# A change to a kernel

A Trainium2 kernel in raw Bass. Each change is traced through the code before it is run; then its result is given, and at the end why.

## The inputs

From the reference program:

~~~python
D_MODEL = 1024
BATCH = 1
SEQ = 256
DEPTH = 2
CTX_LEN = 256
GRID_W = 64
Q_BLOCK = 128
ROPE_BASE = 10000.0
NORM_EPS = 1e-6
MLA_HEADS = 8
MLA_NOPE = 64
MLA_ROPE = 32
MLA_V = 64
Q_LORA = 256
KV_LORA = 128
MLA_WIDTH = MLA_HEADS * MLA_V
CONV_CH = 512
CONV_WIDTH = 31
DIFF_HEADS = 4
DIFF_HD = 64
DIFF_WIDTH = DIFF_HEADS * 2 * DIFF_HD
N_BRANCH = 3
IN_SPLITS = (Q_LORA, KV_LORA, MLA_ROPE, 2 * CONV_CH, DIFF_WIDTH, DIFF_WIDTH, DIFF_WIDTH, N_BRANCH * D_MODEL)
IN_COLS = Q_LORA + KV_LORA + MLA_ROPE + 2 * CONV_CH + 3 * DIFF_WIDTH + N_BRANCH * D_MODEL
N_GROUPS = 4
EXPERTS_PER_GROUP = 8
N_EXPERTS = N_GROUPS * EXPERTS_PER_GROUP
TOP_K_IN_GROUP = 2
EXPERT_FF = 256
kernel_name = 'hybrid_mla_conformer_diffattn_hmoe_block'
~~~

The reference program's inputs, by name, type and shape:

~~~text
x: float32 [1, 256, 1024]
c: float32 [1, 1024]
ctx: float32 [1, 256, 1024]
c_ctx: float32 [1024]
w_ada: float32 [2, 1024, 6144]
b_ada: float32 [2, 6144]
norm1_g: float32 [2, 1024]
w_in: float32 [2, 1024, 6048]
q_norm_g: float32 [2, 256]
w_uq: float32 [2, 256, 768]
kv_norm_g: float32 [2, 128]
w_ukv: float32 [2, 128, 1024]
conv_w: float32 [2, 31, 512]
conv_b: float32 [2, 512]
conv_ln_g: float32 [2, 512]
conv_ln_b: float32 [2, 512]
lam_q1: float32 [2, 64]
lam_k1: float32 [2, 64]
lam_q2: float32 [2, 64]
lam_k2: float32 [2, 64]
diff_subln_g: float32 [2, 128]
w_o_mla: float32 [2, 512, 1024]
w_o_conv: float32 [2, 512, 1024]
w_o_diff: float32 [2, 512, 1024]
w_out: float32 [2, 1024, 1024]
norm2_g: float32 [2, 1024]
w_rg: float32 [2, 1024, 4]
b_rg: float32 [2, 4]
w_re: float32 [2, 1024, 32]
b_re: float32 [2, 32]
w_gate: float32 [2, 32, 1024, 256]
w_up: float32 [2, 32, 1024, 256]
w_down: float32 [2, 32, 256, 1024]
final_g: float32 [1024]
~~~

## The kernel

This version passes the check below. Parts that the changes do not touch are left out, as marked.

~~~python
import math
from contextlib import ExitStack
import numpy as np
import concourse.bass as bass
from concourse import mybir
D = 1024
KD = D // 128
SEQ, CTX = 256, 256
T = CTX + SEQ
DEPTH = 2
GRID_W = 64
ROPE_BASE = 10000.0
# ... lines 13 to 18 left out
NE = NG * EG
# ... lines 20 to 25 left out
NADA = 12
OVER = 15
NSLOT = 6
# ... lines 29 to 54 left out
def build(nc, a):
# ... lines 56 to 65 left out
    with ctx:
# ... lines 67 to 79 left out
        lora = grid(arena[:, 24816:26864], 4)
# ... lines 81 to 88 left out
        h2t = grid(arena[:, 24816:26864], 2)
        xs = grid(arena[:, 0:4096], 4)
        con = sb("con", [128, NC])
        vec = grid(sb("vec", [128, 2 * NV])[:, :], 2)
        ones = sb("ones", [128, 128])
        silc = sb("silc", [128, 2 * KD * 2])
        silz = sb("silz", [128, KD * 32])[:, :]
        ada = [grid(sb(f"ada{l}", [128, 96])[:, :], 48) for l in range(2)]
        mod = [grid(sb(f"mod{l}", [128, 3 * KD * 2])[:, :], 3 * KD) for l in range(2)]
        st = sb("st", [128, 16])
        am = sb("am", [128, 96])
        small = sb("small", [128, 16])
        wr = grid(sb("wr", [128, KD * (NG + NE)])[:, :], KD)
        def slot_places(ring_of):
            return ([ring[:, ring_of[1], :], ring[:, ring_of[2], :], arena[:, 12288:16384],
                     ring[:, ring_of[0], :], arena[:, 0:4096], arena[:, 20720:24816]],
                    [arena[:, c:c + 2048] for c in (8192, 18672, 10240, 4096, 6144, 16384)])
        yg = grid(arena[:, 0:8192], 8)
        fing, g2_halves = x[:, 0, :], x[:, 1, 0:512]
        xg = grid(arena[:, 24816:26864], 2)
        yy = grid(arena[:, 26864:27888], 2)
        hid = grid(arena[:, 27888:28400], 2)
        xgt = grid(arena[:, 28400:29424], 2)
        gt = grid(arena[:, 29424:29936], 2)
        hidt = grid(arena[:, 29936:30192], 2)
        rt = sb("routing", [128, 1500])[:, :]
        rat = [0]
        def rtile(n, dt=f32):
            rat[0] += n
            assert rat[0] <= 1500, rat[0]
            t = rt[:, rat[0] - n:rat[0]]
            return t if dt == f32 else t.bitcast(dt)
        rcon = rtile(NRC)
        lg = grid(arena[:, 18432:18576], 4)
        g4 = [grid(arena[:, 18576 + 16 * n_:18592 + 16 * n_], 4) for n_ in range(3)]
        bigs = arena[:, 30448:31472]
        big = [grid(bigs[:, 128 * n_:128 * n_ + 128], 4) for n_ in range(8)]
        col = [rtile(4) for _ in range(10)]
        c32 = [rtile(32) for _ in range(4)]
        rank2, over2, where2 = rtile(8), rtile(8), rtile(8)
        whats = rtile(2 * 4 * 96)
        place = [arena[:, 43760:43760 + 128 * nt_].rearrange("p (m t c) -> p m t c", m=2, t=nt_) for nt_ in (4, 2)]
        what = [whats[:, 0:192 * nt_].rearrange("p (m t n) -> p m t n", m=2, t=nt_) for nt_ in (4, 2)]
        cmp15 = grid(whats[:, 0:OVER * NE], OVER)
        ov15 = rtile(16)
        meta = [rtile(16, i32) for _ in range(2)]
        idx, dest, wslot = rtile(NE // 2, i32), rtile(NE, i32), rtile(NE)
        idx_o, dest_o, wslot_o = rtile(16, i32), rtile(16, i32), rtile(16)
        icol, dcol, wcol = rtile(1, i32), rtile(1, i32), rtile(1)
        PS = [ctx.enter_context(nc.psum_tensor(f"bank{i}", [128, 512], f32)) for i in range(8)]
        WIDE = {"a": (0, 2, 4, 6), "d": (1, 3, 5, 7)}
        NARROW = {"a": (0,), "d": (1,)}
        bank_of = {}
        CAP = [T // 8, SEQ // 8]
        h2d = [nc.dram_tensor(f"h2_{l}", [8 * CAP[l], D], f32).ap() for l in range(2)]
        yd = [nc.dram_tensor(f"y_{l}", [32 * CAP[l], D // 2], f32).ap() for l in range(2)]
        full = {"a": sem("act_tile_full"), "d": sem("dve_tile_full")}
        empty = {"a": sem("act_tile_empty"), "d": sem("dve_tile_empty")}
        number = {"a": {}, "d": {}}
        ring_ready = [sem(f"ring_ready{s}") for s in range(NRING)]
        unit_end = {}
        loaded = sem("inputs_loaded")
        cvec_loaded, ident_loaded, vec_loaded = sem("cvec_loaded"), sem("ident_loaded"), sem("vec_loaded")
        x_loaded = [sem(f"x_loaded{t}") for t in range(4)]
        router_loaded, fing_loaded = sem("router_loaded"), sem("fing_loaded")
        hid_half = sem("hid_half")
        gu_ready = [sem(f"gu_ready{j}") for j in range(NSLOT)]
        wd_ready = [sem(f"wd_ready{j}") for j in range(NSLOT)]
        quarter_ready = [[sem(f"quarter_ready{b}_{q}") for q in range(1, 4)] for b in range(2)]
        passed = sem("waits_passed")
        lam_sums, lam_exps = sem("lam_sums"), sem("lam_exps")
        consts_set = sem("consts_set")
        silc_tanh, silc_ready = sem("silc_tanh"), sem("silc_ready")
        dve_step, pool_step = sem("dve_step"), sem("pool_step")
        out_ready, out_stored = sem("out_ready"), sem("out_stored")
        NAMES = ["scaled", "sq_ready", "ms_ready", "rs_ready", "xn_a", "xn_d", "shifted_a", "shifted_d", "stat_ready", "recip_ready",
                 "conv_v", "conv_sq", "conv_scaled", "conv_act", "conv_out",
                 "rope_part", "rope_pool", "kr_ready", "pool_set", "scores", "scores_max", "exp_ready",
                 "probs_ready", "pt_full", "pt_ready", "pv_full", "attn_out", "merge_part", "yt_ready", "g1_ready",
                 "outw_ready0", "outw_ready1", "resid", "h2_stored0", "h2_stored1", "gexp_in", "gexp", "mask_ready", "rank_full", "chosen_ready", "what_ready", "place_ready",
                 "tables_ready", "over_ready", "over_tables",
                 "xg_ready0", "xg_ready1", "xgt_full", "xgt_ready", "gu_full", "gtanh", "hid_ready", "ht_full", "hidt_ready",
                 "y_full", "y_act", "y_stored0", "y_stored1", "yg_ready0", "yg_ready1", "yg_ready2", "yg_ready3",
                 "ov_w", "ov_icol", "ov_xg", "ov_pe", "ov_act", "ov_dve", "ov_stored"]
        LAYER0 = {"mask_ready": 4, "rank_full": 1, "chosen_ready": 1, "gexp_in": 1, "gexp": 1, "what_ready": 1, "tables_ready": 2, "over_ready": 1, "over_tables": 1,
                  "scaled": 1, "place_ready": 2, "kr_ready": 1, "g1_ready": 1, "conv_v": 1, "outw_ready0": 16, "outw_ready1": 16,
                  "h2_stored0": 32, "h2_stored1": 32, "gtanh": 33, "ht_full": 33, "hidt_ready": 33, "rope_part": 3, "rope_pool": 3, "pool_set": 2, "merge_part": 8, "yt_ready": 8, "conv_sq": 4, "conv_scaled": 4}
        both = {n: sem(n) for n in LAYER0}
        S = [{n: both[n] if n in LAYER0 else sem(f"{n}_{l}") for n in NAMES} for l in range(DEPTH)]
        def seen(l, name, n):
            return n + l * LAYER0[name]
        def dprob(u):
            return P[:, 2 * (u % 2):2 * (u % 2) + 2, :]
        def attn_units(l):
            tiles = range(0 if l == 0 else 2, 4)
            seen = [CTX if t < CTX // 128 else T for t in range(4)]
            return ([(2 * p + j, t, seen[t]) for p in range(HA // 2) for t in tiles for j in range(2)],
                    [(i, t, seen[t]) for i in range(HD) for t in tiles])
        GATES, ALL = KD * KD, KD * KD + 4 * KD
        MERGE = (1, 0, 2)
        def merge_range(l, g):
            if l == 0:
                n = [3, 3, 2] * 8 + [4] * 8 + [8] * 8 + [4] * 8
            else:
                n = [4] * 14 + [8, 12, 20] + [16] * 4 + [12, 12, 8]
            return sum(n[:g]), sum(n[:g + 1])
        def merge_done(l, r0, r1):
            done = []
            for r_ in range(r0, r1):
                b, r = divmod(r_, ALL)
                if r < GATES and r % KD == KD - 1:
                    done.append(("gate", b, r // KD))
                if r >= GATES and r % 4 == 3:
                    done.append(("branch", b, (r - GATES) // 4))
                for at, unit_, after in ((GATES // 2, "mg", 0), (GATES, "mg", 1), (ALL, "mo", 0)):
                    if r == at - 1:
                        done.append(("ada", 0, (f"mg{2 * b + after}" if unit_ == "mg" else f"mo{b}", l, 0)))
                    if (r_ - KD) % ALL == at - 1 and r_ >= KD:
                        b_ = (r_ - KD) // ALL
                        done.append(("adaT", 0, (f"mg{2 * b_ + after}" if unit_ == "mg" else f"mo{b_}", l, 0)))
            return done
        def loads_of_slot(l, e):
            return e // NSLOT + 1 + l * len(range(e % NSLOT, NB[0], NSLOT))
        def wait_apart(eng, sm, value):
            eng.wait_ge(sm, value)
            eng.sem_inc(passed, 1)
        def con_at(n):
            return con[:, CON[n][0]:CON[n][1]]
        def vec_at(l, n):
            return vec[:, l, VEC[n][0]:VEC[n][1]]
        def rcon_at(n):
            return rcon[:, RCON[n][0]:RCON[n][1]]
        ident = con_at("ident")
        units = [("ada", 0, u) for u in range(4)]
        more = [("ada", 0, u) for u in range(4, NADA)] + [("ada", 1, u) for u in range(NADA)]
        for l in range(DEPTH):
            for kind, i in (("glu", 0), ("lora", 0), ("glu", 1), ("dq", 0), ("ukv", 0), ("dk", 0), ("dv", 0), ("mg0", 0), ("mg1", 0),
                            ("mo0", 0), ("mg2", 0), ("mg3", 0), ("mo1", 0), ("mg4", 0), ("mo2", 0), ("mg5", 0)):
                units.append((kind, l, i))
                if kind not in ("mg0", "mg1", "mg4", "mo2"):
                    units += more[:1]
                    del more[:1]
            if l == 0:
                units_of_0 = len(units)
        assert not more
        unit_no = {u: i for i, u in enumerate(units)}
        first_of_layer1 = unit_no[("glu", 1, 0)]
        ring_of = [[(n_ - 3 + i_) % NRING for i_ in range(3)] for n_ in (units_of_0, len(units))]
        def ada_behind(key):
            n = 0 if key is None else unit_no[key] + 1
            out_ = []
            while n < len(units) and units[n][0] == "ada":
                out_.append(n)
                n += 1
            return out_
        def ada_tmp(n):
            before = [k_[0] for k_ in units[:n] if k_[0] != "ada"]
            if not before or before[-1] in ("lora", "glu"):
                return ka[:, n % 4, :]
            return PT[:, 1, :] if before[-1] in ("dq", "ukv", "dk", "dv") else lora[:, 2, :]
        block = ctx.enter_context(nc.Block())
        @block.tensor
        def _(pe):
            made = {}
            pools = dict(WIDE)
            newest = {}
            def begin(b, name):
                n = len(number[b]) + 1
                made["a"], made["d"] = int(b == "a"), int(b == "d")
                assert (name not in number[b])
                number[b][name] = n
                bank = pools[b][n % len(pools[b])]
                if bank in newest:
                    pe.wait_ge(empty[b], newest[bank])
                newest[bank] = n
                bank_of[name] = PS[bank]
                return PS[bank]
            def all_empty():
                for b in "ad":
                    pe.wait_ge(empty[b], len(number[b]))
            def end(b, ins):
                ins.then_inc(full[b], 1)
            def unit(key):
                n = unit_no[key]
                pe.wait_ge(ring_ready[n % NRING], 16 * (n // NRING + 1))
                return ring[:, n % NRING, :]
            def mm(out, w, rhs, start, stop):
                return nc.tensor.matmul(out, w, rhs, start=start, stop=stop)
            def ada_units(after):
                for n in ada_behind(after):
                    ada_unit(units[n])
            def ada_unit(key):
                _, la, u = key
# ... lines 282 to 291 left out
            def busy_next(b, n):
                bank = pools[b][(len(number[b]) + 1) % len(pools[b])]
                if bank in newest:
                    pe.wait_ge(empty[b], newest[bank])
                keep_busy(PS[bank], n)
            def ada_turn(n):
                _, la, u = units[n]
# ... lines 299 to 322 left out
            def turn_x(l, kind, q, t, src=None):
                s = S[l]
                src = xn[:, t % 2, :] if src is None else src
                for half, ready in ((0, "xn_a"), (1, "xn_d")):
                    pe.wait_ge(s[ready], q + 1)
                    ps = begin("ad"[half], (kind, l, t, half))
# ... lines 329 to 332 left out
            def spread_rows(l, kind, src, c0, tokens):
                for v in tokens:
                    for half in range(2):
                        ps = begin("a", (kind, l, v, half))
# ... lines 337 to 346 left out
            ada_unit(units[0])
            turn_x(0, "n1", 2, 2, xs[:, 2, :])
            ada_unit(units[1])
# ... lines 350 to 352 left out
            ada_unit(units[2])
            ada_turn(1)
            busy_next("a", 7)
            ada_unit(units[3])
# ... lines 357 to 359 left out
            for l in range(DEPTH):
# ... lines 361 to 372 left out
                def glu_tiles(j):
                    w = unit(("glu", l, j))[:, 0:4096].rearrange("p (k n m) -> p k n m", k=KD, n=4)
                    for i in range(2):
                        column_tile("a", ("gluG", l, 2 * j + i), lambda k: w[:, k, 2 * i + 1, :], q0, 128, KD, h,
                                    shifted=l == 0 and i == j == 0)
                        if i == 0 and j == 1:
                            ada_finish(("lora", l, 0))
# ... lines 380 to 386 left out
                w = grid(unit(("lora", l, 0))[:, 0:KD * LW], KD)
                for i, (c0, cols, qq) in enumerate(((0, 128, q0), (128, 128, q0), (256, 128, 0))):
# ... lines 389 to 391 left out
                    column_tile("a", ("lora", l, i), lambda k: w[:, k, c0:c0 + cols], qq, cols, KD, h)
                    if i == 0:
                        ada_finish(("glu", l, 0))
                ps = begin("a", ("lora", l, 3))
# ... lines 396 to 399 left out
                used(("lora", l, 0))
                ada_units(("lora", l, 0))
                glu_tiles(1)
                pe.wait_ge(empty["a"], number["a"][("lora", l, 3)])
# ... lines 404 to 418 left out
                for i in range(6):
                    column_tile("a", ("uq", l, i), lambda k: wq[:, k, 128 * i:128 * i + 128], q0, 128, 2, lora)
                    if i == 0:
                        ada_finish(("dq", l, 0))
                for i in range(4):
                    column_tile("a", ("uk", l, i), lambda k: wkv[:, 128 * i:128 * i + 128], 0, 128, 1, lora[:, 2:3])
                for t in range(4):
                    ps = begin("a", ("uv", l, t))
                    end("a", mm(ps[:, :], lora[:, 2, t * 128:t * 128 + 128], wkv[:, 512:1024], True, True))
# ... lines 428 to 444 left out
                used(("dv", l, 0), "a")
                ada_units(("dv", l, 0))
                ada_finish(("dv", l, 0))
                def conv_norm(u):
                    if u == 0:
                        pe.wait_ge(s["conv_v"], seen(l, "conv_v", 1))
                        sums(("lnM", l), [cv[:, c, q0:T] for c in range(CT)], "d")
                    elif u == 5:
                        pe.wait_ge(s["conv_sq"], seen(l, "conv_sq", CT))
                        sums(("lnV", l), [lora[:, c, q0:T] for c in range(CT)])
                def gate_step(b, c, k):
                    if c % 4 == 0 and k == 0:
                        unit((f"mg{2 * b + c // 4}", l, 0))
                    if k == 0:
                        begin("a", ("gate", l, c, b))
                    w = ring[:, unit_no[(f"mg{2 * b + c // 4}", l, 0)] % NRING, :].rearrange("p (c k m) -> p c k m", c=4, k=KD)
                    ins = mm(bank_of[("gate", l, c, b)][:, 0:T - q0], w[:, c % 4, k, :], h[:, k, q0:T], k == 0, k == KD - 1)
                    if k == KD - 1:
                        end("a", ins)
                        if c % 4 == 3:
                            used((f"mg{2 * b + c // 4}", l, 0), "a")
                def branch_step(b, c, k):
                    if c == 0 and k == 0:
                        unit((f"mo{b}", l, 0))
                        if b == 0:
                            pe.wait_ge(s["conv_out"], CT)
                        elif b == 1:
                            pe.wait_ge(s["attn_out"], len(AU) // 2)
                    if k == 0:
                        begin("d", ("branch", l, c, b))
                    w = ring[:, unit_no[(f"mo{b}", l, 0)] % NRING, :].rearrange("p (c k m) -> p c k m", c=KD, k=4)
                    ins = mm(bank_of[("branch", l, c, b)][:, 0:T - q0], w[:, c, k, :], (oa, cv, qd)[MERGE[b]][:, k, q0:T], k == 0, k == 3)
                    if k == 3:
                        end("d", ins)
                        if c == KD - 1:
                            used((f"mo{b}", l, 0), "d")
                def merge_steps(g):
                    for r_ in range(*merge_range(l, g)):
                        b, r = divmod(r_, ALL)
                        if r < GATES:
                            gate_step(b, r // KD, r % KD)
                        else:
                            branch_step(b, (r - GATES) // 4, r % 4)
                        for what, _, key in merge_done(l, r_, r_ + 1):
                            if what == "ada":
                                ada_units(key)
                            elif what == "adaT":
                                ada_finish(key)
                AU, DU = attn_units(l)
                n_all = len(AU) + len(DU)
                all_empty()
                pools.update(NARROW)
                pe.wait_ge(s["rope_pool"], seen(l, "rope_pool", 3))
                pe.wait_ge(s["pool_set"], seen(l, "pool_set", 2))
                def scores_a(u):
                    i, t, nk = AU[u]
                    if u >= 4:
                        pe.wait_ge(s["exp_ready"], u - 3)
                    mm(PS[2 + u % 4][:, 0:nk], qa[0:96, i, t * 128:t * 128 + 128], ka[0:96, i, 0:nk], True, True) \
                        .then_inc(s["scores"], 1)
                def scores_d(u):
                    i, t, nk = DU[u]
                    g = len(AU) + 2 * u
                    pe.wait_ge(s["exp_ready"], len(AU) if u < 2 else g - 2)
                    for m in range(2):
                        mm(PS[2 + 2 * (u % 2) + m][:, 0:nk], qd[64 * m:64 * m + 64, i, t * 128:t * 128 + 128],
                           kd[64 * m:64 * m + 64, i, 0:nk], True, True).then_inc(s["scores"], 1)
                def turn(g, src, nk):
                    pe.wait_ge(s["probs_ready"], g + 1)
                    if g >= 1:
                        pe.wait_ge(s["pt_ready"], g)
                    for kt in range(nk // 128):
                        last = nc.tensor.transpose(PS[6][:, kt * 128:kt * 128 + 128],
                                                   src[:, kt * 128:kt * 128 + 128], ident)
                    last.then_inc(s["pt_full"], 1)
                def values_pair(p):
                    i, t, nk = AU[2 * p]
                    pe.wait_ge(s["pt_ready"], 2 * p + 2)
                    if p >= 1:
                        pe.wait_ge(s["attn_out"], p)
                    for kt in range(nk // 128):
                        for j in range(2):
                            last = mm(PS[7][64 * j:64 * j + 64, 0:128], va[:, kt, 64 * (i + j):64 * (i + j) + 64],
                                      PT[:, j, kt * 128:kt * 128 + 128], kt == 0, kt == nk // 128 - 1)
                    last.then_inc(s["pv_full"], 1)
                def values_d(u):
                    i, t, nk = DU[u]
                    g = len(AU) + u
                    pe.wait_ge(s["pt_ready"], g + 1)
                    pe.wait_ge(s["attn_out"], len(AU) // 2 + u)
                    for kt in range(nk // 128):
                        last = mm(PS[7][:, 0:128], vd[:, kt, 128 * i:128 * i + 128], PT[:, g % 2, kt * 128:kt * 128 + 128],
                                  kt == 0, kt == nk // 128 - 1)
                    last.then_inc(s["pv_full"], 1)
                scores_a(0)
                scores_a(1)
                conv_norm(0)
                for u in range(len(AU)):
                    turn(u, P[:, u % 4], AU[u][2])
                    if u + 2 < len(AU):
                        scores_a(u + 2)
                    if u >= 2 and u % 2 == 0:
                        values_pair(u // 2 - 1)
                    merge_steps(u)
                    if u:
                        conv_norm(u)
                scores_d(0)
                scores_d(1)
                values_pair(len(AU) // 2 - 1)
                for u in range(len(DU)):
                    turn(len(AU) + u, dprob(u)[:, 0], DU[u][2])
                    if u + 2 < len(DU):
                        scores_d(u + 2)
                    if u >= 1:
                        values_d(u - 1)
                    merge_steps(len(AU) + u)
                values_d(len(DU) - 1)
                pools.update(WIDE)
                for k in range(KD):
                    gate_step(2, 0, k)
                pe.wait_ge(s["exp_ready"], len(AU) + 2 * len(DU))
                pe.wait_ge(s["stat_ready"], 1 + HD)
                ps = begin("a", ("dn", l))
                for i in range(HD):
                    last = mm(ps[32 * i:32 * i + 32, 0:T - q0], ones[:, 0:32], P[:, i, q0:T], True, True)
                end("a", last)
                for c in (1, 2) if l == 0 else (1, 2, 3):
                    for k in range(KD):
                        gate_step(2, c, k)
                pe.wait_ge(s["recip_ready"], 2)
                for i in range(HD):
                    ps = begin("d", ("dnb", l, i))
                    end("d", mm(ps[:, 0:T - q0], ones[32 * i:32 * i + 1, :], P[32 * i:32 * i + 1, 0, q0:T], True, True))
                ada_finish(("mo1", l, 0))
                for c in (3,) if l == 0 else (4,):
                    for k in range(KD):
                        gate_step(2, c, k)
                pe.wait_ge(empty["d"], number["d"][("dnb", l, HD - 1)])
                for c in range(KD):
                    if c >= (4 if l == 0 else 5):
                        for k in range(KD):
                            gate_step(2, c, k)
                    for k in range(4):
                        branch_step(2, c, k)
                ada_units(("mg5", l, 0))
                pe.wait_ge(s["g1_ready"], seen(l, "g1_ready", 1))
                TOK = (0, 1) if l == 0 else (0,)
                spread_rows(l, "g1", mod[l], 2 * KD, TOK)
                ada_finish(("mg5", l, 0))
                TT = 4 - qt0
                NX = 4
                C = (T - q0) // 8
                GS = 128 // C
                pe.wait_ge(empty["d"], len(number["d"]))
                pools["d"] = (1, 3, 5)
                def out_part(ps, t, half, k0, k1):
                    for k in range(k0, k1):
                        last = mm(ps[:, :], yt[k][:, 128 * t:128 * t + 128], outw[half][:, k, :], k == 0, k == KD - 1)
                    return last
                def out_tile(t, half):
                    if t == qt0:
                        pe.wait_ge(s[f"outw_ready{half}"], seen(l, f"outw_ready{half}", 16))
                    ps = begin("d", ("out", l, t, half))
                    end("d", out_part(ps, t, half, 0, KD))
                def router_part(ps, t):
                    if t == qt0:
                        pe.wait_ge(router_loaded, 16 * (l + 1))
                    pe.wait_ge(empty["a"], number["a"][("n2", l, t, 0)])
                    pe.wait_ge(empty["d"], number["d"][("n2", l, t, 1)])
# ... lines 614 to 622 left out
                def rank_tile(j):
                    pe.wait_ge(s["mask_ready"], seen(l, "mask_ready", j + 1))
                    for t in range(j, TT + 1):
                        last = mm(PS[7][:, t * 32:t * 32 + 32], ones[:, :] if j < t else rcon_at("tri"), big[4][:, j, :],
# ... lines 627 to 678 left out
                pools["d"] = (1,)
                def gather_turn(g):
# ... lines 681 to 684 left out
                    for k in range(KD):
                        last = nc.tensor.transpose(PS[2 + k // 4][:, k % 4 * 128:k % 4 * 128 + r],
                                                   xg[0:r, g % 2, k * 128:k * 128 + 128], ident[0:r, 0:r])
                    last.then_inc(s["xgt_full"], 1)
                def up_products(par, slot, full_sem, in_quarters=None):
                    w = slot.rearrange("p (g k m) -> p g k m", g=2, k=KD)
                    for k in range(KD):
                        if in_quarters and k % 2 == 0 and k:
                            pe.wait_ge(in_quarters[k // 2 - 1], 32 * (l + 1))
                        for g in range(2):
                            last = mm(PS[4 + par][64 * g:64 * g + C, 0:FF], xgt[:, par, k * C:k * C + C], w[:, g, k, :],
                                      k == 0, k == KD - 1)
                    last.then_inc(full_sem, 1)
                def hidden_turn(par, full_sem):
                    for k in range(2):
                        last = nc.tensor.transpose(PS[0][:, k * C:k * C + C], hid[0:C, par, k * 128:k * 128 + 128],
                                                   ident[0:C, 0:C])
                    last.then_inc(full_sem, 1)
                def down_products(par, slot, full_sem):
                    w = grid(slot, 2)
                    for k in range(2):
                        for n in range(2):
                            last = mm(PS[6 + par][64 * n:64 * n + C, :], hidt[:, par, k * C:k * C + C],
# ... lines 708 to 710 left out
                def do_up(e):
                    pe.wait_ge(gu_ready[e % NSLOT], 32 * loads_of_slot(l, e))
# ... lines 713 to 715 left out
                    up_products(e % 2, gu[e % NSLOT], s["gu_full"], quarter_ready[NB[l] - 1 - e] if e >= NB[l] - 2 else None)
# ... lines 717 to 721 left out
                def do_down(e):
                    pe.wait_ge(wd_ready[e % NSLOT], 16 * loads_of_slot(l, e))
# ... lines 724 to 726 left out
                    down_products(e % 2, wd[e % NSLOT], s["y_full"])
                keep_busy(PS[2], 9)
# ... lines 729 to 743 left out
                with pe.If(nx > X0):
                    pe.wait_ge(s["y_act"], NB[l])
                    def extra(j):
                        wait_apart(pe, s["ov_xg"], 16 * j + 16)
                        for k in range(KD):
                            last = nc.tensor.transpose(PS[2][:, k * C:k * C + C], xg[0:C, 0, k * 128:k * 128 + 128], ident[0:C, 0:C])
# ... lines 750 to 764 left out
                pools.update(WIDE)
# ... lines 766 to 768 left out
        def _(act):
# ... lines 770 to 777 left out
            def raw_copy(n):
                ps = take(units[n])
# ... lines 780 to 794 left out
            def shifted(l, kind, which, t):
                ps = take((kind, l, t, 0))
# ... lines 797 to 801 left out
            def row_copies(l, kind, tokens):
                for v in tokens:
                    for half in range(2):
                        ps = take((kind, l, v, half))
# ... lines 806 to 829 left out
            for l in range(DEPTH):
# ... lines 831 to 864 left out
                for i in range(3):
                    ps = take(("lora", l, i))
                    t0 = q0 if i < 2 else 0
                    f(lora[:, i, t0:T], ps[:, 0:T - t0], ACT.Copy)
                    ins = f(P[:, i, t0:T], ps[:, 0:T - t0], ACT.Square)
                    give(ins)
                act.wait_ge(empty["a"], A[("lora", l, 2)])
                f(small[:, 15:16], small[:, 15:16], ACT.Copy).then_inc(s["stat_ready"], 1)
                ps = take(("lora", l, 3))
                give(f(P[:, 3, :], ps[:, :], ACT.Copy))
                ada_raw(("lora", l, 0))
# ... lines 876 to 879 left out
                give(f(lora[64:96, 3, :], ps[64:96, :], ACT.Copy))
# ... lines 881 to 914 left out
                def conv_norm(u):
                    if u == 2:
                        act.wait_ge(empty["d"], Dn[("lnM", l)])
                        for c in range(CT):
                            f(lora[:, c, q0:T], cv[:, c, q0:T], ACT.Square).then_inc(s["conv_sq"], 1)
                    elif u == 5:
                        ps = take(("lnV", l))
                        give(f(lora[:, 3, q0:T], ps[:, 0:NQ], ACT.Sqrt, scale=1.0 / CC, bias=eps))
                    elif u == 9:
                        for c in range(CT):
# ... lines 925 to 928 left out
                            f(lora[:, c, q0:T], cv[:, c, q0:T], ACT.Tanh).then_inc(s["conv_act"], 1)
                AU, DU = attn_units(l)
                nA = len(AU)
                def exp_a(u):
# ... lines 933 to 937 left out
                    f(P[:, u % 4, 0:nk], PS[2 + u % 4][:, 0:nk], ACT.Exp, scale=SCALE_A, bias=am[:, c + 2:c + 3],
                      accum_out=am[:, c + 4:c + 5]).then_inc(s["exp_ready"], 1)
                def exp_d(u):
# ... lines 941 to 944 left out
                    for m in range(2):
                        f(dprob(u)[:, m, 0:nk], PS[2 + 2 * (u % 2) + m][:, 0:nk], ACT.Exp, scale=SCALE_D,
                          bias=am[:, c + 2 + m:c + 3 + m], accum_out=am[:, c + 4 + m:c + 5 + m]) \
                            .then_inc(s["exp_ready"], 1)
                def pt_copy(g, nk):
# ... lines 950 to 954 left out
                    f(PT[:, g % 2, 0:nk], PS[6][:, 0:nk], ACT.Copy).then_inc(s["pt_ready"], 1)
# ... lines 956 to 1025 left out
                def xgt_copy(e):
# ... lines 1027 to 1029 left out
                    for b in range(2):
                        ins = f(grid(xgt[:, e % 2, 4 * b * C:4 * b * C + 4 * C], 4),
                                grid(PS[2 + b][:, :], 4)[:, :, C * (e % GS):C * (e % GS) + C], ACT.Copy)
                    ins.then_inc(s["xgt_ready"], 1)
                def gate_tanh(e):
# ... lines 1035 to 1037 left out
                    f(gt[0:C, e % 2, :], PS[4 + e % 2][0:C, 0:FF], ACT.Tanh, scale=0.5).then_inc(s["gtanh"], 1)
                def y_out(e):
# ... lines 1040 to 1043 left out
                    f(yy[0:64 + C, p, :], PS[6 + p][0:64 + C, :], ACT.Copy).then_inc(s["y_act"], 1)
# ... lines 1045 to 1056 left out
                with act.If(nx > X0):
                    act.wait_ge(s["y_stored0"], 16 * ((NB[l] + 1) // 2))
                    def extra(j):
                        act.wait_ge(s["ov_pe"], 4 * j + 1)
                        f(xgt[:, 0, 0:KD * C], PS[2][:, 0:KD * C], ACT.Copy).then_inc(s["ov_act"], 1)
                        act.wait_ge(s["ov_pe"], 4 * j + 2)
                        f(gt[0:C, 0, :], PS[4][0:C, 0:FF], ACT.Tanh, scale=0.5).then_inc(s["ov_act"], 1)
                        if l == 0:
                            act.wait_ge(s["ov_pe"], 4 * j + 4)
                            f(yy[0:64 + C, 0, :], PS[6][0:64 + C, :], ACT.Copy).then_inc(s["ov_act"], 1)
# ... lines 1067 to 1079 left out
        def _(dve):
# ... lines 1081 to 1094 left out
            def ada_finish(key):
                for n in ada_behind(key):
                    ada_evac(units[n])
# ... lines 1098 to 1129 left out
            def shifted(l, kind, which, t):
                ps = take((kind, l, t, 1))
# ... lines 1132 to 1169 left out
            ada_evac(units[0])
            first_copy(3)
            ada_evac(units[1])
            ada_evac(units[2])
            ada_evac(units[3])
# ... lines 1175 to 1200 left out
            for l in range(DEPTH):
# ... lines 1202 to 1241 left out
                ada_finish(("lora", l, 0))
# ... lines 1243 to 1252 left out
                stt(lora[:, 0, q0:T], lora[:, 0, q0:T], vec_at(l, "q_g")[:, 0:1], P[:, 0, q0:T])
                stt(lora[:, 1, q0:T], lora[:, 1, q0:T], vec_at(l, "q_g")[:, 1:2], P[:, 0, q0:T])
                dve.wait_ge(empty["a"], A[("loraS", l, 1)])
                step(V.reciprocal(P[:, 1, :], P[:, 1, :]))
                stt(lora[:, 2, :], lora[:, 2, :], vec_at(l, "kv_g"), P[:, 1, :]).then_inc(s["recip_ready"], 1)
                kr, krt = lora[64:96, 3, CTX:T], PT[64:96, 0, 0:SEQ]
# ... lines 1259 to 1292 left out
                def conv_norm(u):
# ... lines 1294 to 1298 left out
                    elif u == 7:
                        dve.wait_ge(empty["a"], A[("lnV", l)])
                        step(V.reciprocal(lora[:, 3, q0:T], lora[:, 3, q0:T]))
                        for c in range(CT):
                            stt(cv[:, c, q0:T], cv[:, c, q0:T], vec_at(l, "ln_g")[:, c:c + 1], lora[:, 3, q0:T]).then_inc(s["conv_scaled"], 1)
                    elif u == 11:
                        for c in range(CT):
                            dve.wait_ge(s["conv_act"], 2 * c + 2)
                            stt(cv[:, c, q0:T], lora[:, c, q0:T], 1.0, cv[:, c, q0:T], ADD, MUL).then_inc(s["conv_out"], 1)
# ... lines 1308 to 1310 left out
                def peak(g, banks, nk, scale, tiles):
                    c = 8 * (g % 8)
                    for m, b in enumerate(banks):
                        dve.wait_ge(s["scores"], tiles + m + 1)
                        ins = V.reduce_max(am[:, c + m:c + m + 1], PS[b][:, 0:nk], AX.X)
# ... lines 1316 to 1338 left out
                def out_pair(p):
                    i, t, nk = AU[2 * p]
                    out_copy(p, oa[:, i // 2, t * 128:t * 128 + 128], PS[7][:, 0:128])
                def out_d(u):
                    i, t, nk = DU[u]
                    out_copy(nA // 2 + u, qd[:, i, t * 128:t * 128 + 128], PS[7][:, 0:128])
# ... lines 1345 to 1460 left out
                ranks = PS[7][:, 0:32 * nt]
# ... lines 1462 to 1487 left out
                step(V.tensor_copy(c32[3], PS[7][:, 32 * nt:32 * nt + 32]))
# ... lines 1489 to 1539 left out
                def hidden(e):
# ... lines 1541 to 1544 left out
                    stt(hid[0:C, p, :], gt[0:C, p, :], 1.0, PS[4 + p][0:C, 0:FF], ADD, MUL).then_inc(hid_half, 1)
                    dve.wait_ge(hid_half, NB[0] * l + e + 1)
                    stt(hid[0:C, p, :], hid[0:C, p, :], (wslot[0:C, e:e + 1] if e < NE else wslot_o[0:C, 0:1]), PS[4 + p][64:64 + C, 0:FF]).then_inc(s["hid_ready"], 1)
                def hidden_copy(e):
# ... lines 1549 to 1552 left out
                    V.tensor_copy(hidt[:, p, 0:2 * C], PS[0][:, 0:2 * C]).then_inc(s["hidt_ready"], 1)
                def y_scaled(e):
# ... lines 1555 to 1558 left out
                    V.tensor_tensor(yy[0:64 + C, p, :], PS[6 + p][0:64 + C, :], g2_halves[0:64 + C, :], op=MUL).then_inc(s["y_act"], 1)
# ... lines 1560 to 1574 left out
                with dve.If(nx > X0):
                    if l == 1:
                        dve.wait_ge(s["y_stored0"], 16 * ((NB[l] + 1) // 2))
                    def extra(j):
                        dve.wait_ge(s["ov_act"], 3 * j + 2)
                        stt(hid[0:C, 0, :], gt[0:C, 0, :], 1.0, PS[4][0:C, 0:FF], ADD, MUL).then_inc(s["ov_dve"], 1)
                        dve.wait_ge(s["ov_dve"], 3 * j + 1)
                        stt(hid[0:C, 0, :], hid[0:C, 0, :], wcol[0:C, :], PS[4][64:64 + C, 0:FF]).then_inc(s["ov_dve"], 1)
                        dve.wait_ge(s["ov_pe"], 4 * j + 3)
                        V.tensor_copy(hidt[:, 0, 0:2 * C], PS[0][:, 0:2 * C]).then_inc(s["ov_dve"], 1)
                        if l == 1:
                            dve.wait_ge(s["ov_pe"], 4 * j + 4)
                            V.tensor_tensor(yy[0:64 + C, 0, :], PS[6][0:64 + C, :], g2_halves[0:64 + C, :], op=MUL).then_inc(s["ov_act"], 1)
# ... lines 1588 to 1614 left out
        def _(pool):
# ... lines 1616 to 1622 left out
            for l in range(DEPTH):
# ... lines 1624 to 1632 left out
                for n in ada_behind(("glu", l, 1)):
                    pool.wait_ge(empty["d"], Dn[("adaT",) + units[n][1:]])
                G.tensor_copy(ka[64:96, :, :], lora[64:96, 3:4, :].to_broadcast([32, HA, T])).then_inc(s["pool_set"], 1)
# ... lines 1636 to 1714 left out
        def _(sp):
# ... lines 1716 to 1722 left out
            def load(n):
                kind, l, i = units[n]
                slot, src = ring[:, n % NRING, :], a[kind[:2] if kind[:2] in ("mg", "mo") else kind]\
                    [l, int(kind[2]) if kind[:2] in ("mg", "mo") else i]
                if n >= NRING:
                    b, e = unit_end[units[n - NRING]]
# ... lines 1729 to 1731 left out
            for l in range(DEPTH):
# ... lines 1733 to 1735 left out
                while n < len(units) and (l == 1 or n < first_of_layer1):
# ... lines 1737 to 1739 left out
                        sp.dma_start(vec, a["vecs"]).then_inc(vec_loaded, 16)
                    if n == NRING + 2:
                        sp.dma_start(con[:, first_con:], a["con"][:, first_con:]).then_inc(loaded, 16)
                        sp.dma_start(rcon, a["rcon"]).then_inc(loaded, 16)
                        sp.dma_start(wr, a["router"][0]).then_inc(router_loaded, 16)
                b_last = Dn[("branch", l, KD - 1, 1)]
                sp.wait_ge(full["d"], b_last)
                sp.dma_start(outw[0].rearrange("p k n -> p (k n)"), a["out_w"][l, 0]).then_inc(s["outw_ready0"], 16)
                if l == 1:
                    sp.wait_ge(s["xn_a"], 4)
                    sp.wait_ge(s["xn_d"], 4)
                    sp.dma_start(fing, a["final_g"].to_broadcast([128, D])).then_inc(fing_loaded, 16)
                sp.wait_ge(s["pv_full"], len(attn_units(l)[0]) // 2 + len(attn_units(l)[1]))
                sp.dma_start(outw[1].rearrange("p k n -> p (k n)"), a["out_w"][l, 1]).then_inc(s["outw_ready1"], 16)
                def expert_quarters(j, pairs, quarters):
                    for q in range(4):
                        for to, src in pairs:
                            sp.dma_start(to[..., 512 * q:512 * q + 512], src[..., 512 * q:512 * q + 512])                                 .then_inc(quarters[q - 1] if q else gu_ready[j], 16)
                def expert_gu(e):
                    j = e % NSLOT
                    if e >= NSLOT:
                        sp.wait_ge(s["gu_full"], e - NSLOT + 1)
                    if e < NB[l] - 2:
                        for m, n_ in enumerate(("w_gate", "w_up")):
                            sp.dma_start(gu[j][:, 2048 * m:2048 * m + 2048], a[n_][l, e]).then_inc(gu_ready[j], 16)
                    else:
                        expert_quarters(j, [(gu[j][:, 2048 * m:2048 * m + 2048], a[n_][l, e]) for m, n_ in enumerate(("w_gate", "w_up"))],
                                        quarter_ready[NB[l] - 1 - e])
                def expert_wd(e):
                    j = e % NSLOT
                    if e >= NSLOT:
                        sp.wait_ge(s["y_full"], e - NSLOT + 1)
                    sp.dma_start(wd[j], a["w_down"][l, e]).then_inc(wd_ready[j], 16)
                last = [unit_end[units[n - NRING + i]] for i in range(3)]
                sp.wait_ge(full[last[1][0]], last[1][1])
                expert_gu(0)
                sp.wait_ge(full[last[2][0]], last[2][1])
                expert_gu(1)
                expert_wd(1)
                sp.wait_ge(s["yt_ready"], seen(l, "yt_ready", KD))
                expert_gu(2)
                sp.wait_ge(full["d"], Dn[("branch", l, KD - 1, 2)])
                expert_wd(2)
                sp.wait_ge(full[last[0][0]], last[0][1])
                expert_gu(3)
                sp.wait_ge(full["d"], Dn[("out", l, 3, 1)])
                expert_wd(3)
                expert_gu(4)
                sp.wait_ge(s["resid"], 2 * nx_d)
                expert_wd(0)
                expert_wd(4)
                sp.wait_ge(s["xg_ready0"], 16)
                expert_wd(5)
                expert_gu(5)
                if l == 0:
                    sp.dma_start(wr, a["router"][1]).then_inc(router_loaded, 16)
                for e in range(NSLOT, NE):
                    expert_gu(e)
                    expert_wd(e)
                sp.wait_ge(s["over_tables"], seen(l, "over_tables", 1))
                X0 = NB[l] - NE
                def block_loads(j):
                    e = sp.value_load(meta[l][0:1, bass.ds(j, 1)], min_val=0, max_val=NE - 1)
                    return [(gu[2][:, 2048 * m:2048 * m + 2048].unsqueeze(1), a[n_][l][bass.ds(e, 1)].rearrange("e p n -> p e n"))
                            for m, n_ in enumerate(("w_gate", "w_up"))] \
                        + [(wd[2].unsqueeze(1), a["w_down"][l][bass.ds(e, 1)].rearrange("e p n -> p e n"))]
                if X0:
                    sp.wait_ge(s["gu_full"], NE - NSLOT + 1)
                    sp.wait_ge(s["y_full"], NE - NSLOT + 1)
                    gate_, up_, down_ = block_loads(0)
                    expert_quarters(2, [gate_, up_], quarter_ready[0])
                    sp.dma_start(*down_).then_inc(wd_ready[2], 16)
                nx = sp.value_load(meta[l][0:1, 15:16], min_val=0, max_val=OVER)
                with sp.If(nx > X0):
                    sp.wait_ge(s["gu_full"], NE if X0 else 27)
                    sp.wait_ge(s["y_full"], NB[l] if X0 else 27)
                    def extra(j):
                        for to, src in block_loads(j + X0):
                            sp.dma_start(to, src).then_inc(s["ov_w"], 16)
                        wait_apart(sp, s["ov_stored"], 16 * j + 16)
                    extra(0)
                    with sp.If(nx > X0 + 1):
                        with sp.Fori(1, OVER - X0) as j:
                            with sp.If(nx > j + X0):
                                extra(j)
                for p in range(2):
                    sp.wait_ge(s[f"y_stored{p}"], 16 * ((NB[l] + 1 - p) // 2))
                ym = yd[l].rearrange("(m t p two) d -> m t p (two d)", m=2, p=128, two=2)
                for t in ((2, 3, 0, 1) if l == 0 else (2, 3)):
                    n_ = t - (0 if l == 0 else 2)
                    for m in range(2):
                        sp.dma_start(yg[:, 2 * n_ + m, :], ym[m, n_]).then_inc(s[f"yg_ready{t}"], 16)
            for t in range(2):
                sp.wait_ge(out_ready, t + 1)
                sp.dma_start(a["out"][128 * t:128 * t + 128, :],
                             h[:, 2 * t:2 * t + 2, :].rearrange("p k n -> p (k n)")).then_inc(out_stored, 16)
            sp.wait_ge(out_stored, 32)
def tables():
    con = np.zeros((128, NC), np.float32)
    con[:, 0:128] = np.eye(128)
    con[:, 128:160] = np.arange(128)[:, None] % 32 == np.arange(32)
    tok = np.arange(SEQ)
    row, colm = (tok // GRID_W).astype(np.float32), (tok % GRID_W).astype(np.float32)
    for dim, c, s_, rows in ((2 * DH // 2, "cos_d", "sin_d", None), (ROPE, "cos_a", "sin_a", 64)):
        n = dim // 4
        inv = (np.float32(ROPE_BASE) ** (-np.arange(n, dtype=np.float32) / np.float32(n))).astype(np.float32)
        ang = np.concatenate([row[:, None] * inv, colm[:, None] * inv], -1).astype(np.float32)
        cos, sin = np.cos(ang).T, np.sin(ang).T
        if rows is None:
            con[:, CON[c][0]:CON[c][1]] = np.concatenate([cos] * 4)
# ... lines 1850 to 1863 left out
def kernel(x, c, ctx, c_ctx, w_ada, b_ada, norm1_g, w_in, q_norm_g, w_uq, kv_norm_g, w_ukv, conv_w, conv_b,
# ... lines 1865 to 1895 left out
    arrays = {
# ... lines 1897 to 1903 left out
        "lora": flat(win[:, None, :, :, 0:LW], 3),
# ... lines 1905 to 1920 left out
    for name, v in arrays.items():
        v = np.ascontiguousarray(v)
        given[f"{name}_in"] = v
        aps[name] = nc.dram_tensor(f"{name}_in", v.shape, mybir.dt.float32, kind="ExternalInput").ap()
    out = nc.dram_tensor("result", (SEQ, D), mybir.dt.float32, kind="ExternalOutput").ap()
# ... lines 1926 to 1928 left out
~~~

## The check

Each version is built for the chip and then run in the instruction-level simulator with its race detector on. The run must end, and the outputs must be finite and agree with the reference within bounds. A version can fail by a data race, a semaphore race, a deadlock, NaN or inf, wrong values, a read of memory that it has not written, or a refusal by the build. The simulator fills memory that was never written with NaN and refuses most reads of bytes that still belong to an earlier tile.

## Change 1, to the kernel above

~~~diff
--- before.py
+++ after.py
@@ -137,7 +137,8 @@
         icol, dcol, wcol = rtile(1, i32), rtile(1, i32), rtile(1)
         PS = [ctx.enter_context(nc.psum_tensor(f"bank{i}", [128, 512], f32)) for i in range(8)]
         WIDE = {"a": (0, 2, 4, 6), "d": (1, 3, 5, 7)}
-        NARROW = {"a": (0,), "d": (1,)}
+        NARROW = [{"a": (0,), "d": (1,)}, {"a": (0, 8), "d": (1, 9)}]
+        PS += [PS[0][:, 256:512], PS[1][:, 256:512]]
         bank_of = {}
         CAP = [T // 8, SEQ // 8]
         h2d = [nc.dram_tensor(f"h2_{l}", [8 * CAP[l], D], f32).ap() for l in range(2)]
@@ -226,8 +227,9 @@
                             ("mo0", 0), ("mg2", 0), ("mg3", 0), ("mo1", 0), ("mg4", 0), ("mo2", 0), ("mg5", 0)):
                 units.append((kind, l, i))
                 if kind not in ("mg0", "mg1", "mg4", "mo2"):
-                    units += more[:1]
-                    del more[:1]
+                    two = 2 if (kind, l) == ("lora", 1) else 1
+                    units += more[:two]
+                    del more[:two]
             if l == 0:
                 units_of_0 = len(units)
         assert not more
@@ -493,7 +495,7 @@
                 AU, DU = attn_units(l)
                 n_all = len(AU) + len(DU)
                 all_empty()
-                pools.update(NARROW)
+                pools.update(NARROW[l])
                 pe.wait_ge(s["rope_pool"], seen(l, "rope_pool", 3))
                 pe.wait_ge(s["pool_set"], seen(l, "pool_set", 2))
                 def scores_a(u):
@@ -560,6 +562,8 @@
                     merge_steps(len(AU) + u)
                 values_d(len(DU) - 1)
                 pools.update(WIDE)
+                for bank in NARROW[l]["a"][1:] + NARROW[l]["d"][1:]:
+                    newest[bank - 8] = max(newest[bank - 8], newest[bank])
                 for k in range(KD):
                     gate_step(2, 0, k)
                 pe.wait_ge(s["exp_ready"], len(AU) + 2 * len(DU))
~~~

### Trace

1. The diff, hunk by hunk.
   - `NARROW` becomes a list per layer. Layer 1 gets "a": (0, 8) and "d": (1, 9), and `PS += [PS[0][:, 256:512], PS[1][:, 256:512]]` makes entries 8 and 9.
   - The unit order takes two `more` entries after ("lora", 1), touching ring slots and `ada_tmp`.
   - `pools.update(NARROW[l])` selects the layer's pools for the attention window.
   - After `pools.update(WIDE)`, `newest[0]` and `newest[1]` take the larger tile number of both halves.

2. Names and shapes. Entries 8 and 9 are views of 256 columns in physical banks 0 and 1. In layer 1 `T - q0` is 512 - 256 = 256, so gate tiles `[:, 0:T - q0]` and branch tiles fit exactly. Layer 0 keeps single banks, where its 512-wide tiles are needed. Widths fit.

3. Do any 512-wide ada tiles land in the layer 1 window? `more` has 8 + 12 = 20 entries. Twelve kinds per layer take one, so layer 0 takes 12 and 8 remain. Layer 1 now gives glu 1, lora 2, glu 1, dq 1, ukv 1, dk 1, dv 1: 8. None is left for mo0 and later. `ada_finish(("dv", l, 0))` precedes the window. Closed.

4. Does moving an ada unit disturb slots? From the second one after lora up to mo0 the numbers shift by one; after mo0 they are as before, since one ada unit vanished there. `len(units)` is unchanged, so `ring_of` stands. Two units behind lora use `ka[:, n % 4, :]` with consecutive n, hence distinct rows. `ada_finish(("lora", l, 0))` loops over both on PE and DVE. The bodies of `ada_unit`, `ada_turn` and `ada_raw` are left out, so nothing more is decided here.

5. Accumulation groups. A start in one half clears the written bits of the whole bank, by the Trainium skill's PSUM page. Could another group be open then? Gate tiles follow each other in program order. The only other "a" tile in the window is lnV at u = 5: after `merge_steps(5)` 6 * 4 = 24 steps are done, a multiple of 8, so no gate group is open. lnM at u = 0 precedes all merge steps. Clearing bits leaves finished data alone, so the sums survive.

6. Does `begin` still keep PE away from a bank being read? It does `bank = pools[b][n % len(pools[b])]` and `pe.wait_ge(empty[b], newest[bank])`. Keys 0 and 8 are separate. With tiles n, n+1, n+2 alternating over 1, 9, 1, tile n+1 waits for tile n-1 only. Tile n may still be under evacuation in the other half of the same physical bank.

7. Run layer 1. The steps per g are fourteen 4s, then 8, 12, 20. After g = 13: 56 steps; g = 14 covers 56..63, the last gate tile. g = 15 covers 64..75, three branch tiles of four matmuls. Say tile n goes to PS[9]; its fourth matmul increments `full["d"]`, and DVE starts reading bank 1, columns 256..511. PE goes straight to tile n+1 in PS[1], columns 0..255, waiting only for `empty["d"]` >= n-1. No score, probability or value wait lies between `branch_step` calls inside one `merge_steps`. The first pair may find the other half fresh or long released, so it too starts at once. g = 16 repeats this over five more tiles.

8. Is disjoint columns enough? The same PSUM page states that TensorE writing and VectorE or ScalarE reading one bank × 32-partition quadrant collide even at disjoint columns, and must be guarded by bank. Both accesses cover all 128 partitions. Previously `empty["d"]` >= n ordered tile n's read before tile n+1's write; now nothing does. The "a" side has the same shape: a gate tile in bank 0's other half can start while ACT reads its predecessor.

9. Exit from the window. The `max` over both halves makes the next tile in banks 0 or 1 wait for the later one; evacuations are given in order. Layer 1's steps total 56 + 40 + 64 + 32 = 192 = 2 * 96, so no group is open there. Both keys exist. No wait was added that lacks a producer, so no deadlock appears.

10. Weighing. Shapes, unit counts and accumulation bits hold. The fault met first is PE writing one half of bank 0 or 1 while ACT or DVE reads the other half, with no wait ordering them; back-to-back branch tiles in g = 15 and g = 16 make it plain. The forecast is a PSUM bank conflict reported as a race; the remaining doubt is whether the detector works by bank rather than by bytes.

Verdict before the run: it fails with a data race (chance of passing: 17 in 100).

### Result

The version failed with a data race.

~~~text
PsumBankConflict: PSUM bank conflict (core 0): PE WRITE(bank0) and the earlier Activation READ(bank0) both use PSUM bank 0, partitions 0-31, and nothing orders them: the earlier instruction is Activation instruction #529 and engine PE is only synchronized with Activation instructions through #527.
Prior Instruction I-6995 : ACT Activation wait:S[conv_v]>=2 out=[dt.float32@arena_set+16640:[[44272, 128], [1, 256]]] in=[dt.float32@bank0_set+256:[[512, 128], [1, 256]], 0, 0.5, 0] func=ActivationFunctionType.Tanh  update:S[act_tile_empty]++1
Current Instruction I-3769 :  PE Matmult wait:S[act_tile_empty]>=152 out=[dt.float32@bank0_set:[[512, 128], [1, 256]]] in=[dt.float32@arena_set+20976:[[44272, 128], [1, 256]], dt.float32@arena_set+40688:[[44272, 128], [1, 128]]] start_tensor_calc=True stop_tensor_calc=False tile_size=(128, 128) tile_position=(0, 0) 
~~~

## Trying a fix

Step 8 found this on its "a" side: Activation #529 still reads the gate tile at `bank0_set+256`, while PE's Matmult starts the next at `bank0_set`, having waited only for `act_tile_empty` >= 152. Activation is known through #527. Consecutive tiles need different banks, with waits naming each bank's last reader.

~~~diff
--- before.py
+++ after.py
@@ -138,6 +138,5 @@
         PS = [ctx.enter_context(nc.psum_tensor(f"bank{i}", [128, 512], f32)) for i in range(8)]
         WIDE = {"a": (0, 2, 4, 6), "d": (1, 3, 5, 7)}
-        NARROW = [{"a": (0,), "d": (1,)}, {"a": (0, 8), "d": (1, 9)}]
-        PS += [PS[0][:, 256:512], PS[1][:, 256:512]]
+        NARROW = [{"a": (0,), "d": (1,)}, {"a": (0, 1), "d": (0, 1)}]
         bank_of = {}
         CAP = [T // 8, SEQ // 8]
@@ -255,4 +254,5 @@
             pools = dict(WIDE)
             newest = {}
+            owner = {}
             def begin(b, name):
                 n = len(number[b]) + 1
@@ -262,6 +262,7 @@
                 bank = pools[b][n % len(pools[b])]
                 if bank in newest:
-                    pe.wait_ge(empty[b], newest[bank])
+                    pe.wait_ge(empty[owner.get(bank, b)], newest[bank])
                 newest[bank] = n
+                owner[bank] = b
                 bank_of[name] = PS[bank]
                 return PS[bank]
@@ -295,5 +296,5 @@
                 bank = pools[b][(len(number[b]) + 1) % len(pools[b])]
                 if bank in newest:
-                    pe.wait_ge(empty[b], newest[bank])
+                    pe.wait_ge(empty[owner.get(bank, b)], newest[bank])
                 keep_busy(PS[bank], n)
             def ada_turn(n):
@@ -455,4 +456,5 @@
                         pe.wait_ge(s["conv_sq"], seen(l, "conv_sq", CT))
                         sums(("lnV", l), [lora[:, c, q0:T] for c in range(CT)])
+                        pools.update(NARROW[l])
                 def gate_step(b, c, k):
                     if c % 4 == 0 and k == 0:
@@ -496,5 +498,5 @@
                 n_all = len(AU) + len(DU)
                 all_empty()
-                pools.update(NARROW[l])
+                pools.update(NARROW[0])
                 pe.wait_ge(s["rope_pool"], seen(l, "rope_pool", 3))
                 pe.wait_ge(s["pool_set"], seen(l, "pool_set", 2))
@@ -563,6 +565,4 @@
                 values_d(len(DU) - 1)
                 pools.update(WIDE)
-                for bank in NARROW[l]["a"][1:] + NARROW[l]["d"][1:]:
-                    newest[bank - 8] = max(newest[bank - 8], newest[bank])
                 for k in range(KD):
                     gate_step(2, 0, k)
~~~

In layer 1 gates, then branches, alternate over whole banks 0 and 1, and `owner` selects the semaphore of the bank's last reader. Sharing starts after `lnV`, when `conv_sq` implies that `lnM` was evacuated. No gate group is open at a pool change. The new risk is a deadlock: a gate may wait for DVE or a branch for ACT, and those engines' evacuation order is left out. It likely follows the merge ranges. Chance of passing: 82 in 100.

The patched version passed the check.

The run confirms that the waits by bank and owner order these accesses and that no deadlock appears; the patched version was not run on a chip. This cures the fault. After `lnV`, consecutive tiles of a pool still alternate over two places in layer 1's window, but both pools now share the same two banks, where change 1 gave each pool two places of its own. It gives up the half banks and, for layer 1's first three gate tiles, the overlap. "Consecutive tiles need different banks" is too strong: one bank with a wait for the predecessor would also do. The forecast guessed at the left-out evacuation order.

## Why change 1 failed

The rule is that two engines must not use one bank and 32-partition quadrant unordered, even at disjoint columns. The Trainium skill's PSUM page states it with measurements: a TensorE write overlapping a ScalarE read raises `PSUM_COLLISION`, and colliding reads mostly return wrong data. Before the change, a single entry per pool made each tile wait for its predecessor. A chip would be harmed whenever the two overlap in time; this kernel was not run on one.

The trace in hindsight. The forecast was right. Steps 6 and 8 decided it, and both hold. Step 7 followed the "d" branch tiles in bank 1, but the message names the "a" side in bank 0, which step 8 gave as "the same shape". Step 4's claim that `ada_finish` "loops over both on PE" rests on a PE body that is left out; the DVE loop is printed. The failing run settles step 10's doubt: the detector works by bank, since the reported columns are disjoint. The patched version passed with the ada move of step 4 kept, so that move hid no second fault that this check reports.

To carry over. When a PSUM bank is split into halves used as separate buffers, check that the wait before each TensorE write covers the reader of the other half too, because the collision rule goes by bank and quadrant, not by columns.
